# A change to a kernel

A Trainium2 kernel in raw Bass. Each change is traced through the code before it is run; then its result is given, and at the end why.

## The inputs

From the reference program:

~~~python
D_MODEL = 1024
BATCH = 1
SEQ = 128
DEPTH = 2
DEC_BATCH = 1
DEC_SEQ = 256
PAST_LEN = 128
GRID_W = 64
EPS = 1e-6
CONV_CH = 512
CONV_WIDTH = 31
N_Q_HEADS = 8
N_KV_HEADS = 2
Q_PER_KV = N_Q_HEADS // N_KV_HEADS
HEAD_DIM = 128
Q_BLOCK = 128
ROPE_THETA = 10000.0
ATTN_WIDTH = N_Q_HEADS * HEAD_DIM
KV_WIDTH = N_KV_HEADS * HEAD_DIM
IN0_WIDTH = 2 * CONV_CH + ATTN_WIDTH + 2 * KV_WIDTH
OUT0_WIDTH = CONV_CH + ATTN_WIDTH
SPLIT0 = [CONV_CH, 2 * CONV_CH, 2 * CONV_CH + ATTN_WIDTH, 2 * CONV_CH + ATTN_WIDTH + KV_WIDTH]
RET_HEADS = 8
RET_DK = 128
RET_DV = 256
RET_CHUNK = 128
RET_QK_WIDTH = RET_HEADS * RET_DK
RET_V_WIDTH = RET_HEADS * RET_DV
IN1_WIDTH = 2 * RET_QK_WIDTH + 3 * RET_V_WIDTH
SPLIT1 = [RET_QK_WIDTH, 2 * RET_QK_WIDTH, 2 * RET_QK_WIDTH + RET_V_WIDTH, 2 * RET_QK_WIDTH + 2 * RET_V_WIDTH]
N_GROUPS = 4
EXPERTS_PER_GROUP = 4
N_EXPERTS = N_GROUPS * EXPERTS_PER_GROUP
EXPERT_FF = 512
TOP_K = 2
~~~

The reference program's inputs, by name, type and shape:

~~~text
x_prompt: float32 [1, 128, 1024]
x_sample: float32 [1, 256, 1024]
cache_k0: float32 [1, 2, 128, 128]
cache_v0: float32 [1, 2, 128, 128]
state_ret_fwd1: float32 [1, 8, 128, 256]
state_ret_bwd1: float32 [1, 8, 128, 256]
c: float32 [1, 1024]
c_ctx: float32 [1024]
norm_mix_g0: float32 [1024]
mod_w0: float32 [1024, 6144]
mod_b0: float32 [6144]
in_w0: float32 [1024, 2560]
conv_w0: float32 [31, 512]
conv_b0: float32 [512]
conv_norm_g0: float32 [512]
conv_norm_b0: float32 [512]
q_norm_g0: float32 [128]
k_norm_g0: float32 [128]
out_w0: float32 [1536, 1024]
norm_ffn_g0: float32 [1024]
moe_grp_w0: float32 [1024, 4]
moe_grp_b0: float32 [4]
moe_rtr_w0: float32 [4, 1024, 4]
moe_rtr_b0: float32 [4, 4]
moe_w_gate0: float32 [16, 1024, 512]
moe_w_up0: float32 [16, 1024, 512]
moe_w_down0: float32 [16, 512, 1024]
norm_mix_g1: float32 [1024]
mod_w1: float32 [1024, 6144]
mod_b1: float32 [6144]
in_w1: float32 [1024, 8192]
ret_decay_fwd1: float32 [8]
ret_decay_bwd1: float32 [8]
out_w1: float32 [2048, 1024]
norm_ffn_g1: float32 [1024]
moe_grp_w1: float32 [1024, 4]
moe_grp_b1: float32 [4]
moe_rtr_w1: float32 [4, 1024, 4]
moe_rtr_b1: float32 [4, 4]
moe_w_gate1: float32 [16, 1024, 512]
moe_w_up1: float32 [16, 1024, 512]
moe_w_down1: float32 [16, 512, 1024]
final_norm_g: float32 [1024]
~~~

## The kernel

This version passes the check below. Parts that the changes do not touch are left out, as marked.

~~~python
from contextlib import ExitStack
import numpy as np
import concourse.bass as bass
from concourse import mybir
F32 = mybir.dt.float32
I32 = mybir.dt.int32
U32 = mybir.dt.uint32
ALU = mybir.AluOpType
ACT = mybir.ActivationFunctionType
AX = mybir.AxisListType.X
P = 128
D = 1024
KD = D // P
# ... lines 14 to 17 left out
NSLOT = 8
# ... lines 19 to 32 left out
RH, DK, DV = 8, 128, 256
NG, EG, NE = 4, 4, 16
PAIRS = NE // 2
FF = 512
CAP = 64
# ... lines 38 to 40 left out
DIRECT = PAIRS - 2
BY_ROWS = (4, 5)
UROWS = 2 * OVC
YROWS = (DIRECT + MORE) * P
# ... lines 45 to 49 left out
C_DF, C_DB, C_MF, C_MB = 462, 590, 718, 846
# ... lines 51 to 54 left out
C_ALL = 1643
# ... lines 56 to 61 left out
def plan_retention():
# ... lines 63 to 65 left out
        return [("out", j, i) for i in range(a, b)]
    e = jobs("q0", "k0") + [("gate", 0, 0)] + jobs("v0") + [("turn", 0, 0)] + jobs("f0", "b0")
    f = jobs("v1", "f1", "b1")
    e += [("A", 0, 0)] + f[0:2] + [("B", 0, 0)] + f[2:4] + [("A", 1, 0)] + f[4:6] + [("C", 0, 0)] + f[6:7]
    e += [("B", 1, 0)] + f[7:9]
    f = jobs("v2", "f2", "b2")
    e += [("A", 2, 0)] + [("C", 1, 0)] + outs(0, 0, 6) + [("B", 2, 0)] + f[0:2] + [("A", 3, 0)] + f[2:4]
    e += [("C", 2, 0)] + f[4:5] + [("B", 3, 0)] + f[5:9] + [("C", 3, 0)]
    e += jobs("q1", "k1") + outs(1, 0, 3) + [("turn", 1, 0)]
    v, f = jobs("v3"), jobs("f3", "b3")
    e += [("A", 4, 0)] + outs(1, 3, 6) + [("B", 4, 0)] + v[0:1] + [("A", 5, 0)] + v[1:2] + [("C", 4, 0)] + v[2:3]
    e += [("B", 5, 0)] + f[0:1] + [("A", 6, 0)] + f[1:2] + [("C", 5, 0)] + f[2:3] + [("B", 6, 0)]
    e += f[3:5] + [("A", 7, 0)] + f[5:6] + outs(2, 0, 3) + [("B", 7, 0)] + outs(2, 3, 6)
    e += [("C", 6, 0)] + [("half", 3, i) for i in range(3)] + [("C", 7, 0)] + outs(3, 0, 6)
    return e
RET = plan_retention()
MODS_BEHIND = [[(0, 4)], [(0, 5)], [(0, 6), (0, 7)], [(0, 8)], [(0, 9), (0, 10)], [(0, 11)], [(1, 0), (1, 1)], [(1, 2)], [(1, 3)]]
MODS_BEHIND = [[("mod", l, c) for l, c in m] for m in MODS_BEHIND]
MODS_ATTENTION = [("mod", 1, c) for c in range(MODS, 3 * MODS)]
PRE_TAPS, QK_TAPS = 7, 4
def plan_taps():
    left, order, prior = {}, [], None
    for n in range(3 * TAPS):
        for b in range(3):
            if n == PRE_TAPS * b:
                left[b] = 0
        b = min((b for b in left if left[b] < TAPS), key=lambda b: (b == prior, left[b], b))
        order.append((b, left[b]))
        left[b] += 1
        prior = b
    return order
# ... lines 97 to 113 stand in the diff
    def put(kind, layer, chunks, slots):
        for i, c in enumerate(chunks):
            STREAM.append((kind, layer, c))
            PLACE.append(slots[i % len(slots)])
    use = [("mod", 0, c) for c in range(MODS)] + [("in", 0, 0), ("in", 0, 1)]
    for n in range(3 * TT):
        use += [("in", 0, 2 + n // TT)] + MODS_BEHIND[n]
    use += MODS_ATTENTION + [("out", 0, c) for c in (1, 2, 0)]
    first = sorted(set(use), key=use.index)
    done = {key: max(n for n, k in enumerate(use) if k == key) for key in first}
    held = [None] * 5
    for key in first:
        i = min(range(5), key=lambda i: -1 if held[i] is None else done[held[i]])
        held[i] = key
        put(key[0], key[1], [key[2]], [i])
    put_moe(0)
    seen = []
    for kind, step, _ in RET:
        key = ("in", 1, step) if kind == "job" else ("out", 1, step) if kind == "out" else None
        if key and key not in seen:
            seen.append(key)
    for n, (kind, layer, c) in enumerate(seen):
        put(kind, layer, [c], [TERMS if n == len(seen) - 1 else (3, 0)[n % 2]])
    put_moe(1)
plan_stream()
INDEX = {key: i for i, key in enumerate(STREAM)}
USES = [sum(PLACE[j] == PLACE[i] for j in range(i)) for i in range(len(STREAM))]
BEFORE = [max([j for j in range(i) if PLACE[j] == PLACE[i]], default=None) for i in range(len(STREAM))]
JOBS = {}
for _c, _k in ((0, CB), (1, CB), (2, TT), (3, TT), (4, TT)):
    for _t in range(_k):
# ... lines 145 to 177 left out
def unit_counts(l, p):
    n, d = OVS * (PAIRS * l + p), OVS * (2 * l + max(p - DIRECT, 0))
# ... lines 180 to 188 left out
JOB_EVENTS = [e for e in RET if e[0] == "job"]
OUT_EVENTS = [e for e in RET if e[0] == "out"]
SHARED = [use for e in RET for use in bank_uses(e)]
ROPES = [e for e in JOB_EVENTS if e[1][0] in "qk" and e[2] > 0]
UNTIL = {e: n for n, e in enumerate(SHARED)}
COPIED = [e for e in JOB_EVENTS if e[2] == 0 or e[1] in PLAIN or (e[1][0] in "fb" and e[2] == 2)]
COPY_NO = {e: n + 1 for n, e in enumerate(COPIED)}
OUT_NO = {e: n + 1 for n, e in enumerate(OUT_EVENTS)}
ROPE_NO = {e: n + 1 for n, e in enumerate(ROPES)}
ROPED = {e: sum(r in RET[:RET.index(e)] for r in ROPES) for e in OUT_EVENTS}
LAST_JOB = JOBS[(1,) + JOB_EVENTS[-1][1:]]
def backbone_kernel(nc, x_in, cst, par, fgain, cache_k, cache_v, st_in, mod_w, in_w, out_w, w_gate,
                    w_up, w_down, y_out, new_k, new_v, st_out):
    with ExitStack() as ctx:
        def sb(name, shape, dt=F32):
            return ctx.enter_context(nc.sbuf_tensor(name, shape, dt))[:]
        def sem(name):
            return ctx.enter_context(nc.semaphore(name))
        PS = ctx.enter_context(nc.psum_tensor("PS", [P, 8, 512], F32))
        ring = sb("ring", [P, NRING * SLOT])
        x = sb("x", [P, TT, D])
        hT = sb("hT", [P, KD, NT])
        gate_row = sb("gate_row", [P, 2, D])
        C = sb("C", [P, C_ALL])
        V = sb("V", [P, V_ALL])
        cond = sb("cond", [P, KD, 32])
        modc = sb("modc", [P, 2, 48, 2])
        gain = sb("gain", [P, 4, KD, 2])
        stat = sb("stat", [P, 64])
        counts = sb("counts", [P, PAIRS], I32)
# ... lines 219 to 224 stand in the diff
        eps = C[:, C_EPS:C_EPS + 1]
        iota_cap = C[:, C_IOTA:C_IOTA + CAP]
        def slot(i):
            if i < NRING:
                return ring[:, i * SLOT:(i + 1) * SLOT]
            o = LOW + (i - NRING) * SLOT
            return area[:, o:o + SLOT]
        def cutter(*areas):
            left = [[a, 0, n] for a, n in areas]
            def take(*shape):
                n = int(np.prod(shape))
                a = next(a for a in left if a[1] + n <= a[2])
                v = a[0][:, a[1]:a[1] + n]
                a[1] += n
                if len(shape) == 1:
                    return v
                names = "abcd"[:len(shape)]
                return v.rearrange(f"p ({' '.join(names)}) -> p {' '.join(names)}", **dict(zip(names, shape)))
            return take
        hd = [nc.dram_tensor(f"hd{l}", [NT, D], F32).ap() for l in range(2)]
        yd = nc.dram_tensor("yd", [YROWS + OVS * UROWS, D], F32).ap()
        m = cutter((area, LOW))
        ysb, sgate, rs, key, lg = m(D), m(FF), m(10, TT), m(TT, 16), m(TT, 20)
        m(1776 - D - FF - 10 * TT - 36 * TT)
        h, G, hid, hidT = m(TT, D), m(2, D), m(FF), m(4, P)
        sel, sel_ov = m(TT, P), m(TT, P)
        gd, ge, cd, oh, es, o1, o2 = (m(TT, 4) for _ in range(7))
        em, mem7, ke = m(TT, 16), m(2 * TT + 1, 16), m(TT, 16)
        mem = mem7[:, TT:2 * TT, :]
        row, cntf, pre, brows = m(2, TT), m(PAIRS), m(PAIRS), m(NE)
        wl, wl2, there = m(TT, 4), m(TT, 4), m(2, TT)
        xn = h
        parts = ysb[:, 0:NT].rearrange("p (a b) -> p a b", a=TT)
        diag_f = G.rearrange("p a b -> p (a b)").rearrange("p (c k j) -> p c k j", c=2, k=KD)
        hc = cutter((hT.rearrange("p a b -> p (a b)"), KD * NT))
        gT, gT_ov, y_ov = hc(KD, P), hc(KD, P), hc(D)
        over = y_ov[:, 0:TT * NE * OVS].rearrange("p (a b) -> p a b", b=OVS)
        more = y_ov[:, 512:512 + PAIRS * OVS].rearrange("p (a b) -> p a b", b=OVS)
        tri = y_ov[:, 640:640 + PAIRS * PAIRS].rearrange("p (a b) -> p a b", b=PAIRS)
# ... lines 264 to 272 stand in the diff
        vv = a0(4, KH, HD)
        kT = a0(KH, 4, P)
        kc = a0(KH, HD)
        qT, ctap = a0(QH, NT), a0(2, CVN)
        oT = slot(5)[:, 0:QH * NT].rearrange("p (a b) -> p a b", a=QH)
        diag_0 = slot(5)[:, 0:2 * D].rearrange("p (c k j) -> p c k j", c=2, k=KD)
        tm = tmp2.rearrange("p a b c -> p (a b c)")
        squares = slot(5)[:, 2 * D:2 * D + 4 * HD]
        qk_cos, qk_sin = (slot(5)[:, 3 * D + 512 * i:3 * D + 512 * i + 512].rearrange("p (a t n) -> p a t n", a=2, t=2)
                          for i in range(2))
        sig = tm[:, 0:CB * NT].rearrange("p (a b) -> p a b", a=CB)
        pr = tm[:, 0:3 * NT].rearrange("p (a b) -> p a b", a=3)
        prT = tm[:, 3 * NT:5 * NT].rearrange("p (a b) -> p a b", a=2)
        z = qk.rearrange("p a b c -> p (a b c)")[:, 0:TT * CONV].rearrange("p (a b) -> p a b", a=TT)
        aT = apad.rearrange("p a b -> p (a b)")[:, 0:CB * NT].rearrange("p (a b) -> p a b", a=CB)
        s45 = cutter((ring[:, 4 * SLOT:6 * SLOT], 2 * SLOT))
        sg1, v1 = [s45(2, TT, 512)], [s45(TT, 512)]
        k1T, q1T = s45(4, NT), s45(4, NT)
        s6, s7 = cutter((slot(6), SLOT)), cutter((slot(7), SLOT))
        term = slot(TERMS).rearrange("p (a k n) -> p a k n", a=4, k=4)
        hsum = slot(SUMS)[:, 0:4 * 512].rearrange("p (a k n) -> p a k n", a=4, k=4)
        products = slot(SUMS)[:, 4 * 512:5 * 512]
        masks, ktok, kd = s6(RH, 2, P), s6(TT, 512), s6(4, P)
        v1.append(s7(TT, 512))
        st0, st1, smask = s7(2, 2, DV), s7(2, DV), s7(2, TT, P)
        a1 = cutter((area, LOW))
        yr, dec = a1(TT, 2, DV), a1(5, 2 * RH)
        a1(1776 - TT * 2 * DV - 10 * RH)
        sg1.append(a1(2, TT, 512))
        mixT, mix, stout, rtmp = a1(4, NT), a1(TT, DV), a1(2, DV), a1(2, 512)
        qtok = yr.rearrange("p a b c -> p a (b c)")
        smask_v = smask.rearrange("p a b c -> p (a b c)").rearrange("p (a b) -> p a b", a=TT)
# ... lines 305 to 311 stand in the diff
            "sumsq", "rms", "xn_ready", "xnT_mm", "hT_dve", "hT_act", "x_ready"))
        diag_ready, gate_mm, gate_copied, proj_mm, out_slot, out_mm, out_add = map(sem, (
            "diag_ready", "gate_mm", "gate_copied", "proj_mm", "out_slot", "out_mm", "out_add"))
        sig_done, glu_done, qk_copied, qk_sq, qk_rms, qk_ready, qkT_mm, qkT_copied = map(sem, (
            "sig_done", "glu_done", "qk_copied", "qk_sq", "qk_rms", "qk_ready", "qkT_mm", "qkT_copied"))
        s_mm, s_max, exp_done, pr_ready, prT_mm, prT_copied, o_mm, o_copied, kv_out = map(sem, (
            "s_mm", "s_max", "exp_done", "pr_ready", "prT_mm", "prT_copied", "o_mm", "o_copied", "kv_out"))
        pad_zero, conv_pool, conv_dve, ln_mm, ln_var, ln_std, z_ready, zT_mm, aT_ready = map(sem, (
            "pad_zero", "conv_pool", "conv_dve", "ln_mm", "ln_var", "ln_std", "z_ready", "zT_mm", "aT_ready"))
        router_part, router_copied = sem("router_part"), sem("router_copied")
        router_mm, route_d, route_e, mem_ready, rank_mm, counts_ready, hback_mm, h_copied = map(sem, (
            "router_mm", "route_d", "route_e", "mem_ready", "rank_mm", "counts_ready", "hback_mm", "h_copied"))
        sel_ready, idx_mm, idx_ready, h_stored, gath_mm, gath_copied, egate_mm, eup_mm, silu_done, hid_ready = map(sem, (
            "sel_ready", "idx_mm", "idx_ready", "h_stored", "gath_mm", "gath_copied", "egate_mm", "eup_mm", "silu_done",
            "hid_ready"))
        hidT_mm, hidT_copied, down_mm, y_copied, pair_stored, rows_ready, y1_scaled = map(sem, (
            "hidT_mm", "hidT_copied", "down_mm", "y_copied", "pair_stored", "rows_ready", "y1_scaled"))
        early_ready = sem("early_ready")
        rest_loaded = sem("rest_loaded")
        in_half = sem("in_half")
        half_ready, half_sq = sem("half_ready"), sem("half_sq")
        qk_inv = sem("qk_inv")
        hsum_ready, term_ready, prod_mm, sums_done = map(sem, ("hsum_ready", "term_ready", "prod_mm", "sums_done"))
        prod_copied = sem("prod_copied")
        yd_filled, combined, selw_ready, selT_mm, selT_copied, y_gated, scat_mm, x_added = map(sem, (
            "yd_filled", "combined", "selw_ready", "selT_mm", "selT_copied", "y_gated", "scat_mm", "x_added"))
        g_loaded = [sem("g_loaded0"), sem("g_loaded1")]
        y1_back, y2_back = ([sem(f"y{i}_back{t}") for t in range(TT)] for i in (1, 2))
        expert_free = [sem("gate_free"), sem("up_free"), sem("down_free")]
        gate_half, up_half, down_half = map(sem, ("gate_half", "up_half", "down_half"))
        ov_pe, ov_act, ov_dve, ov_key, ov_stored = map(sem, ("ov_pe", "ov_act", "ov_dve", "ov_key", "ov_stored"))
        ov_picks = sem("ov_picks")
        dec_ready, mask_exp, mask_ready, job_copied, rope_done, turn_mm, turn_copied = map(sem, (
            "dec_ready", "mask_exp", "mask_ready", "job_copied", "rope_done", "turn_mm", "turn_copied"))
        kd_ready, rA_mm, smask_ready, st1_ready, rB_mm, yr_ready, yr_sq, yr_rms, mix_ready = map(sem, (
            "kd_ready", "rA_mm", "smask_ready", "st1_ready", "rB_mm", "yr_ready", "yr_sq", "yr_rms", "mix_ready"))
        mixT_mm, mixT_copied, stout_ready, state_out = map(sem, ("mixT_mm", "mixT_copied", "stout_ready", "state_out"))
        st_loaded = [sem("st_loaded0"), sem("st_loaded1")]
        y_ready, y_stored, fg_loaded = sem("y_ready"), sem("y_stored"), sem("fg_loaded")
        dve_chain, pool_chain = sem("dve_chain"), sem("pool_chain")
        def target(step):
            part = int(step[1])
            dst = sg1[part % 2][:, "fb".index(step[0]), :, :] if step[0] in "fb" else {
                "q": qtok, "k": ktok, "v": v1[part % 2]}[step[0]]
            return dst.rearrange("p a b -> p (a b)")
        def need(eng, s, value):
            if not isinstance(value, int) or value > 0:
                eng.wait_ge(s, value)
        def cols(t):
            return slice(t * P, (t + 1) * P)
# ... lines 362 to 368 stand in the diff
            return slot(PLACE[i]).rearrange("p (k n) -> p k n", n=MODW if kind == "mod" else D if wide else 512)
        def released(eng, i):
            kind, l, c = STREAM[i]
            if kind == "mod":
                eng.wait_ge(mod_mm, 12 * l + c + 1)
            elif kind == "in":
                eng.wait_ge(proj_mm, JOBS[(l, c, CB - 1 if l == 0 and c < 2 else TT - 1)])
            elif kind == "out" and l == 0:
                s = [1, 2, 0].index(c)
                eng.wait_ge(out_slot if s < 2 else out_mm, s + 1 if s < 2 else 6)
            elif kind == "out":
                eng.wait_ge(out_mm, 6 + OUT_NO[("out", c, 5)])
            else:
                eng.wait_ge(expert_free[c % 6 // 2], 2 * (PAIRS * l + c // 6) + c % 2 + 1)
        block = ctx.enter_context(nc.Block())
        @block.sync
        def _(sp):
            def fill(i, src):
                sp.dma_start(slot(PLACE[i]), src).then_inc(ring_loaded[PLACE[i]], 16)
            def free(i):
                if BEFORE[i] is not None:
                    released(sp, BEFORE[i])
            def expert(l, c):
                return (w_gate, w_up, w_down)[c % 6 // 2][l][c // 6 * 2 + c % 2]
            def kept(l, k):
                if l == 0 and k == 5:
                    sp.wait_ge(out_slot, 2)
                elif l == 0 and k > 5:
                    sp.wait_ge(o_mm, 2 * TT)
                    sp.wait_ge(kv_out, 64)
                    sp.wait_ge(conv_pool, 1)
                elif l == 1 and k == SUMS:
                    sp.wait_ge(proj_mm, LAST_JOB)
                    sp.wait_ge(sums_done, 6 * len(STEPS1) - 4)
                elif l == 1 and k == 4:
                    sp.wait_ge(mix_ready, 6)
                    sp.wait_ge(rB_mm, TT * 6)
                elif l == 1 and k == 6:
                    sp.wait_ge(rA_mm, 3 * RH)
                    sp.wait_ge(smask_ready, RH)
                    sp.wait_ge(kd_ready, RH)
                elif l == 1 and k > 4:
                    sp.wait_ge(rB_mm, TT * RH)
                    sp.wait_ge(yr_sq, RH)
            sp.dma_start(V[:, 0:V_EARLY], par[:, 0:V_EARLY]).then_inc(par_loaded, 16)
            sp.dma_start(C[:, 0:C_EARLY], cst[:, 0:C_EARLY]).then_inc(par_loaded, 16)
            for t in range(TT):
                sp.dma_start(x[:, t, :], x_in[t * P:(t + 1) * P, :]).then_inc(x_loaded[t], 16)
            for i, (kind, l, c) in enumerate(STREAM):
                if i == 2:
                    sp.dma_start(slot(PLACE[MODS])[:, 0:SLOT // 2], in_w[0][0][:, 0:SLOT // 2]).then_inc(in_half, 16)
                if i == MODS:
                    sp.dma_start(slot(PLACE[i])[:, SLOT // 2:], in_w[0][0][:, SLOT // 2:]).then_inc(ring_loaded[PLACE[i]], 16)
                    sp.dma_start(V[:, V_EARLY:], par[:, V_EARLY:]).then_inc(rest_loaded, 16)
                    sp.dma_start(C[:, C_EARLY:], cst[:, C_EARLY:]).then_inc(rest_loaded, 16)
                    continue
                if kind != "moe":
                    free(i)
                    if kind == "mod":
                        src = mod_w[l][c]
                    elif kind == "in":
                        src = in_w[l][c if l == 0 else STEP_CHUNK[c[0]] + int(c[1])]
                    else:
                        src = out_w[l][c]
                    if PLACE[i] == TERMS and l == 1 and kind == "out":
                        sp.wait_ge(proj_mm, LAST_JOB)
                    fill(i, src)
                else:
                    if c == 0:
                        sp.wait_ge(x_ready, TT * (2 * l + 1))
# ... lines 439 to 444 stand in the diff
                    free(i)
                    fill(i, expert(l, c))
            sp.wait_ge(expert_free[2], 4 * PAIRS - 2)
            sp.dma_start(fg, fgain).then_inc(fg_loaded, 16)
            for t in range(TT):
                sp.wait_ge(y_ready, t + 1)
                sp.dma_start(y_out[t * P:(t + 1) * P, :], h[:, t, :]).then_inc(y_stored, 16)
            sp.wait_ge(y_stored, 16 * TT)
        @block.tensor
        def _(pe):
            def first_modulation(h, part):
                i = INDEX[("mod", 0, 2 * h + part)]
                arrived(pe, i)
                if h and part == 0:
                    pe.wait_ge(mod_copied, 1)
                w = slot(PLACE[i]).rearrange("p (k b n) -> p k b n", k=4, b=2)
                for kk in range(4):
                    for b in range(2):
                        j = 2 * b + kk % 2
                        mm = pe.matmul(PS[32 * j:32 * j + 32, FIRST_MOD, :], cond[:, 4 * part + kk, :], w[:, kk, b, :],
                                       start=part == 0 and kk < 2, stop=part == 1 and kk >= 2)
                mm.then_inc(mod_mm, 1)
            def first_columns(h):
                pe.wait_ge(mod_copied, h + 1)
                for i in range(4):
                    o = 16 * h + 4 * i
                    mm = pe.matmul(PS[:, FIRST_COLS, o:o + 4], modrow[:, 1 - h, i * P:(i + 1) * P],
                                   C[:, C_SEL4:C_SEL4 + 4], start=True, stop=True)
                mm.then_inc(mod_col_mm, 1)
            def columns(l, g):
                pe.wait_ge(mod_copied, g + 2)
                for i in range(4):
                    o = ((g % 3) * 4 + i) * 8
                    mm = pe.matmul(PS[:, MOD_COLS[l], o:o + 8], modrow[:, g % 2, i * P:(i + 1) * P],
                                   C[:, C_SEL8:C_SEL8 + 8], start=True, stop=True)
# ... lines 480 to 660 left out
            conv_back(0)
            out0(1)
            conv_back(1)
            conv_back(2)
            out0(2)
            def experts(l):
                s = 2 * l + 1
                norm_turn(s)
                for kk in range(2):
                    for j in range(4):
                        o = V_RW + 160 * l + 20 * (4 * kk + j)
                        mm = pe.matmul(PS[32 * j:32 * j + 32, 3, 0:NT], V[:, o:o + 32], hT[:, 4 * kk + j, :],
                                       start=kk == 0, stop=kk == 1)
                mm.then_inc(router_part, 1)
                pe.wait_ge(router_copied, l + 1)
                for t in range(TT):
                    mm = pe.matmul(PS[:, 2, 20 * t:20 * t + 20], parts[:, t, :], C[:, C_SEL20:C_SEL20 + 20],
                                   start=True, stop=True)
                mm.then_inc(router_mm, 1)
                back_to_h(s, 1)
                back_to_h(s, 2)
                pe.wait_ge(mem_ready, l + 1)
                for v in range(TT + 1):
                    mm = pe.matmul(PS[:, 3, 0:64], ones if v else C[:, C_UPPER:C_UPPER + P],
                                   mem7[:, TT - v:TT - v + 4, :].rearrange("p a b -> p (a b)"), start=v == 0, stop=v == TT)
                mm.then_inc(rank_mm, 1)
                pe.wait_ge(h_copied, 6 * l + 6)
                base = PAIRS * l
                def here(c):
                    i = INDEX[("moe", l, c)]
# ... lines 691 to 696 stand in the diff
                    pe.wait_ge(early_ready, rows_count(l, p))
                    for t in range(TT):
                        mm = pe.matmul(PS[:, 7, p:p + 1], sel_ov[:, t, :], C[:, C_TOK + t:C_TOK + t + 1],
                                       start=t == 0, stop=t == TT - 1)
                    mm.then_inc(idx_mm, 1)
                def turn_tokens(p, half):
                    pe.wait_ge(g_loaded[rows_buffer(l, p)], rows_landed(l, p))
                    for i in range(4):
                        k = 4 * half + i
                        mm = pe.transpose(PS[:, 2 + half, i * P:(i + 1) * P], G[:, rows_buffer(l, p), k * P:(k + 1) * P], ident)
                    mm.then_inc(gath_mm, 1)
                def next_tokens(p, half):
                    if p + 1 < BY_ROWS[l]:
                        if half == 0:
                            pe.wait_ge(sel_ready, sel_count(l, p + 1))
                        gather(half, sel).then_inc(gath_mm, 1)
                    elif p + 1 < PAIRS:
                        turn_tokens(p + 1, half)
                def up(j, p, half_mm):
                    W = [[], []]
                    for half in range(2):
                        w = here(6 * p + 2 * j + half)
                        if j == 0:
                            pe.wait_ge(gath_copied, 2 * (base + p) + half + 1)
                        for k in range(4):
                            for e in range(2):
                                mm = pe.matmul(PS[64 * e:64 * e + 64, j, :], gT[:, 4 * half + k, 64 * e:64 * e + 64],
                                               w[e][k], start=half == 0 and k == 0, stop=half == 1 and k == 3)
                        if half == 0:
                            mm.then_inc(half_mm, 1)
# ... lines 727 to 759 left out
                def scatter(p, n):
                    t, half = BACK[n]
                    return pe.matmul(PS[:, BACK_BANK[p - DIRECT][n], :], selT[:, t, :],
# ... lines 763 to 779 left out
                def unit(p, a, b, c, e, W):
# ... lines 781 to 787 left out
                    if p >= DIRECT:
                        pe.wait_ge(x_added, 6 * (2 * l + p - DIRECT) + 6)
                    up_few(0, W[0:2]).then_inc(ov_pe, 1)
                    up_few(1, W[2:4]).then_inc(ov_pe, 1)
                    if p >= DIRECT:
                        pe.wait_ge(ov_dve, c + 1)
                        turn_picks(sel_ov).then_inc(ov_pe, 1)
                    pe.wait_ge(ov_dve, c + (1 if p < DIRECT else 2))
# ... lines 796 to 800 left out
                    if p >= DIRECT:
# ... lines 802 to 810 left out
                def pair(p):
                    g, direct = base + p, p >= DIRECT
                    a, b, c, _, e = unit_counts(l, p)
                    da, db, dc = STEPS[direct]
                    d = 2 * l + p - DIRECT
# ... lines 816 to 841 left out
                    need(pe, y_copied, 2 * (DIRECT * l + min(p, DIRECT)))
                    need(pe, ov_act, b)
                    W += down(p)
                    if direct:
                        pe.wait_ge(selT_copied, d + 1)
                        if p == DIRECT:
# ... lines 848 to 855 left out
                    with pe.Else():
# ... lines 857 to 860 left out
                        else:
                            pe.wait_ge(y_copied, 2 * (DIRECT * l + p) + 2)
# ... lines 863 to 903 left out
            for ev in RET:
# ... lines 905 to 951 left out
                elif kind == "turn":
# ... lines 953 to 955 left out
                    pe.wait_ge(rope_done, ROPE_NO[("job", f"k{a}", 2)])
# ... lines 957 to 979 left out
                elif kind == "B":
# ... lines 981 to 983 left out
                    need(pe, mixT_copied, 2 * sum(e[0] == "C" for e in RET[:RET.index(ev)]))
# ... lines 985 to 997 left out
                elif kind == "C":
                    pe.wait_ge(mix_ready, a + 1)
                    if a == RH - 2:
                        pe.wait_ge(yr_ready, TT * RH)
# ... lines 1002 to 1009 left out
        def _(act):
# ... lines 1011 to 1022 left out
            def norm_stats(s, t):
# ... lines 1024 to 1031 left out
                act.activation(stat[:, 4 + t:5 + t], stat[:, t:t + 1], ACT.Sqrt, bias=eps, scale=1.0 / D).then_inc(rms, 1)
            def last_stats(s):
# ... lines 1034 to 1037 left out
                act.activation(stat[:, 13:14], stat[:, 12:13], ACT.Identity, bias=eps, scale=1.0 / D).then_inc(half_sq, 1)
                act.wait_ge(x_ready, TT * s)
                act.activation(xn[:, 2, 512:D], x[:, 2, 512:D], ACT.Square, accum_out=stat[:, 2:3]).then_inc(sumsq, 1)
                act.wait_ge(half_sq, 2 * l + 2)
                act.wait_ge(sumsq, TT * s + 3)
                act.activation(stat[:, 6:7], stat[:, 2:3], ACT.Sqrt, bias=stat[:, 13:14], scale=1.0 / D).then_inc(rms, 1)
# ... lines 1044 to 1167 left out
            def experts(l):
# ... lines 1169 to 1191 left out
                def unit(p, a, b, at, stored, n, bound):
# ... lines 1193 to 1201 left out
                    if p >= DIRECT:
# ... lines 1203 to 1205 left out
                    if p < DIRECT:
# ... lines 1207 to 1219 left out
                def pair(p):
                    g, direct = base + p, p >= DIRECT
                    a, b, c, o, _ = unit_counts(l, p)
                    da, db, dc = STEPS[direct]
                    d = 2 * l + p - DIRECT
# ... lines 1225 to 1257 left out
                    else:
                        need(act, pair_stored, 16 * (DIRECT * l + p))
# ... lines 1260 to 1263 left out
                        act.wait_ge(y_copied, 2 * (DIRECT * l + p) + 2)
# ... lines 1265 to 1329 left out
            for d in range(2):
                for h0, pc in ((0, (0, 1)[d]), (1, (2, 3)[d])):
                    act.activation(dec[:, h0, d * RH:(d + 1) * RH], lgam[:, d * RH:(d + 1) * RH], ACT.Exp,
                                   scale=C[:, C_POS + pc:C_POS + pc + 1])
            act.activation(dec[:, 2, :], lgam, ACT.Exp, scale=float(P)).then_inc(dec_ready, 1)
            for a in range(RH):
                for d in range(2):
                    o = (C_DF, C_DB)[d]
                    i = act.activation(masks[:, a, d, :], C[:, o:o + P], ACT.Exp, scale=lgam[:, d * RH + a:d * RH + a + 1])
                i.then_inc(mask_exp, 1)
            spare = k1T.rearrange("p a b -> p (a b)")[:, 0:TT * DV].rearrange("p (a b) -> p a b", a=TT)
            for ev in RET:
# ... lines 1342 to 1382 left out
                elif kind == "B":
                    if a == RH - 1:
                        preload(ACT.Sqrt)
                    act.wait_ge(yr_ready, TT * a + TT)
                    for t in range(TT):
                        for d in range(2):
                            out = (spare if a == RH - 1 else mix, smask_v)[d][:, t, :]
# ... lines 1390 to 1394 left out
                elif kind == "C":
# ... lines 1396 to 1406 left out
                    if a + 2 < RH:
                        act.wait_ge(st1_ready, a + 1)
                        load_state(a + 2)
            act.wait_ge(state_out, 32 * RH)
# ... lines 1411 to 1415 left out
        def _(pool):
# ... lines 1417 to 1430 left out
            def experts(l):
# ... lines 1432 to 1445 left out
                pool.wait_ge(pair_stored, 16 * DIRECT * (l + 1))
                pool.wait_ge(ov_stored, 32 * OVS * DIRECT * (l + 1) + 16)
                pool.wait_ge(expert_free[2], 2 * (base + DIRECT))
# ... lines 1449 to 1454 left out
            for i in range(MORE):
                pool.dma_start(yd[(DIRECT + i) * P:(DIRECT + i + 1) * P, :], C[:, 0:D]).then_inc(yd_filled, 16)
            experts(0)
            for a in range(RH):
                pool.wait_ge(mask_exp, a + 1)
                i = pool.tensor_tensor(masks[:, a, :, :], masks[:, a, :, :],
                                       C[:, C_MF:C_MF + 2 * P].rearrange("p (a b) -> p a b", a=2), ALU.mult)
                i.then_inc(mask_ready, 1)
            pool.wait_ge(dec_ready, 3)
            for a in range(RH):
                step = f"k{a // 4}"
                pool.wait_ge(job_copied, COPY_NO[("job", step, 0)])
                pool.wait_ge(rope_done, ROPE_NO[("job", step, 2)])
                need(pool, rA_mm, 3 * a)
                for i, (t, d) in enumerate(((0, 0), (0, 1), (1, 0), (2, 1))):
                    o = (a % 4) * P
                    w = pool.tensor_scalar(kd[:, i, :], ktok[:, t, o:o + P], dec[:, 1, d * RH + a:d * RH + a + 1],
# ... lines 1472 to 1475 left out
        def _(dve):
# ... lines 1477 to 1513 left out
            def scaled(s, t):
# ... lines 1515 to 1520 left out
                else:
                    dve.scalar_tensor_tensor(h[:, t, :], x[:, t, :], stat[:, 8 + t:9 + t], fg, ALU.mult,
                                             ALU.mult).then_inc(y_ready, 1)
            def norm(s, ahead=0):
# ... lines 1525 to 1532 left out
                for t in range(ahead, 2):
# ... lines 1534 to 1587 left out
            for i in range(2):
                g = V[:, V_QKG + HD * i:V_QKG + HD * i + HD]
                dve.tensor_tensor(qk_cos[:, i], C[:, C_COS:C_COS + 2 * P].rearrange("p (t n) -> p t n", t=2),
                                  g.unsqueeze(1).to_broadcast([P, 2, P]), ALU.mult)
                for t in range(2):
                    sin, out = (v.rearrange("p (x y j) -> p x y j", x=2, y=2)
                                for v in (C[:, C_SIN + P * t:C_SIN + P * t + P], qk_sin[:, i, t, :]))
# ... lines 1595 to 1677 left out
            def experts(l):
# ... lines 1679 to 1691 left out
                desc = C[:, C_DESC:C_DESC + 4].unsqueeze(1).to_broadcast(t4)
                earlier = C[:, C_EARLIER:C_EARLIER + 16].rearrange("p (e j) -> p e j", e=4).unsqueeze(1).to_broadcast(t44)
# ... lines 1694 to 1701 left out
                ahead = ke.rearrange("p t (e j) -> p t e j", e=4)
                dve.tensor_tensor(em4, other, own, ALU.is_gt)
                link(dve.tensor_tensor(ahead, other, own, ALU.is_equal))
                link(dve.tensor_tensor(ahead, ahead, earlier, ALU.mult))
                link(dve.tensor_tensor(ahead, ahead, em4, ALU.add))
                link(dve.tensor_reduce(cd, ahead, AX, ALU.add))
# ... lines 1708 to 1714 left out
                def picks(p, dst):
                    keys = key[:, :, 2 * p:2 * p + 2].unsqueeze(3).to_broadcast([P, TT, 2, CAP])
                    places = iota_cap.unsqueeze(1).unsqueeze(1).to_broadcast([P, TT, 2, CAP])
                    return dve.tensor_tensor(dst.rearrange("p t (e c) -> p t e c", e=2), keys, places, ALU.is_equal)
                def weighted(p, pick):
                    o = 2 * (p - DIRECT)
                    pick = pick.rearrange("p t (e c) -> p t e c", e=2)
                    return dve.tensor_tensor(pick, pick, wl[:, :, o:o + 2].unsqueeze(3).to_broadcast([P, TT, 2, CAP]), ALU.mult)
                def weighted_few(p):
                    o = 2 * (p - DIRECT)
# ... lines 1725 to 1749 left out
                steps = C[:, C_STEP:C_STEP + OVS]
# ... lines 1751 to 1754 left out
                link(dve.tensor_tensor(tri, pre.unsqueeze(1).to_broadcast([P, PAIRS, PAIRS]),
                                       C[:, C_TRI:C_TRI + PAIRS * PAIRS].rearrange("p (a b) -> p a b", a=PAIRS), ALU.mult))
                link(dve.tensor_reduce(pre, tri, AX, ALU.add))
                link(dve.scalar_tensor_tensor(brows.rearrange("p (a b) -> p a b", b=2),
                                              pre.unsqueeze(2).to_broadcast([P, PAIRS, 2]), float(UROWS),
                                              C[:, C_E64:C_E64 + NE].rearrange("p (a b) -> p a b", b=2), ALU.mult, ALU.add))
# ... lines 1761 to 1763 left out
                land = C[:, C_LAND:C_LAND + 2 * OVS].rearrange("p (e u) -> p e u", e=2)
# ... lines 1765 to 1774 left out
                kept = 2 * DIRECT
# ... lines 1776 to 1798 left out
                def add(p, n):
                    t, half = BACK[n]
                    c = slice(half * 512, half * 512 + 512)
                    return dve.tensor_tensor(x[:, t, c], x[:, t, c], PS[:, BACK_BANK[p - DIRECT][n], :], ALU.add)
                def pair(p):
                    g, direct, last = base + p, p >= DIRECT, p == PAIRS - 1
                    a, b, c, _, e = unit_counts(l, p)
                    d = 2 * l + p - DIRECT
# ... lines 1807 to 1810 left out
                    if p + 1 <= DIRECT:
# ... lines 1812 to 1814 left out
                        elif p + 1 == DIRECT:
# ... lines 1816 to 1833 left out
                    if p == DIRECT:
                        dve.wait_ge(gate_copied, 4 * s + 4)
                        dve.wait_ge(pair_stored, 16 * DIRECT * (l + 1))
                        dve.wait_ge(ov_stored, 32 * OVS * DIRECT * (l + 1) + 16)
# ... lines 1838 to 1936 left out
            def roped(ev):
                _, a, b = ev
                src = (qtok if a[0] == "q" else ktok)[:, b, :].rearrange("p (a b) -> p a b", a=4)
                need(dve, rope_done, ROPE_NO[ev] - 1)
                rope(rtmp[:, 0, :].rearrange("p (a b) -> p a b", a=4), rtmp[:, 1, :].rearrange("p (a b) -> p a b", a=4),
                     src, 4, C[:, C_COS + P * (b - 1):C_COS + P * b],
                     C[:, C_SIN + P * (b - 1):C_SIN + P * b]).then_inc(rope_done, 1)
# ... lines 1944 to 1978 left out
            ahead = {0: ("job", "f1", 1), 1: ("job", "b1", 2), 2: ("job", "v2", 1), 3: ("job", "b2", 1), 4: ("A", 5, 0),
                     5: ("A", 6, 0), 6: ("out", 2, 0)}
            order = list(RET)
            for a, ev in ahead.items():
                order.remove(("C", a, 0))
                order.insert(order.index(ev), ("C", a, 0))
            for ev in order:
# ... lines 1986 to 1995 left out
                elif kind == "out":
# ... lines 1997 to 2001 left out
                    need(dve, rope_done, ROPED[ev])
# ... lines 2003 to 2006 left out
                    if a == 3 and half:
                        i.then_inc(x_ready, 1)
                        dve.wait_ge(x_ready, 6 + t + 1)
                        if t == 1:
                            dve.wait_ge(state_out, 32 * RH)
# ... lines 2012 to 2018 left out
                elif kind == "A":
                    dve.wait_ge(rA_mm, 3 * a + 1)
                    dve.wait_ge(mask_ready, a + 1)
# ... lines 2022 to 2028 left out
                    for d in range(2):
                        i = dve.scalar_tensor_tensor(st1[:, d, :], st0[:, a % 2, d, :], dec[:, 2, d * RH + a:d * RH + a + 1],
                                                     PS[:, 5, d * DV:(d + 1) * DV], ALU.mult, ALU.add)
                    i.then_inc(st1_ready, 1)
                elif kind == "B":
                    need(dve, mix_ready, a)
                    for t in range(TT):
                        own, state = ((6, None), (7, 3), (4, 5))[t]
                        dve.wait_ge(rB_mm, TT * a + t + 1)
                        if t == 0:
                            dve.tensor_copy(yr[:, 0].rearrange("p a b -> p (a b)"), PS[:, own, :]).then_inc(yr_ready, 1)
                            continue
                        for d in range(2):
                            c = slice(d * DV, (d + 1) * DV)
                            j = mark(dve.tensor_scalar(yr[:, t, d, :], PS[:, state, c],
                                                       dec[:, 0, d * RH + a:d * RH + a + 1], None, ALU.mult))
# ... lines 2045 to 2047 left out
                elif kind == "C":
# ... lines 2049 to 2062 left out
def shape_constants():
# ... lines 2064 to 2069 left out
    c[:, C_DF:C_DF + P] = np.maximum(i[None, :] - i[:, None], 0)
# ... lines 2071 to 2090 left out
    c[:, C_POS] = i + 1
    c[:, C_POS + 1] = P - i
    c[:, C_POS + 2] = P - 1 - i
    c[:, C_POS + 3] = i
    c[:, C_EPS] = EPS
    for t in range(TT):
        c[:, C_TOK + t] = t * P + i
    c[:, C_E64:C_E64 + NE] = np.arange(NE) * CAP - 1
    c[:, C_DESC:C_DESC + 4] = np.arange(4, 0, -1)
    c[:, C_EARLIER:C_EARLIER + 16] = np.tril(np.ones((4, 4)), -1).reshape(-1)
    c[:, C_STEP:C_STEP + OVS] = CAP + np.arange(OVS) * OVC
    c[:, C_LAND:C_LAND + 2 * OVS] = OVC
    c[:, C_LAND] = CAP
    c[:, C_TRI:C_TRI + PAIRS * PAIRS] = np.tril(np.ones((PAIRS, PAIRS)), -1).reshape(-1)
    return c
def kernel(**inputs):
    import numpy as _np
    import concourse.bacc as _bacc
    from concourse import mybir as _mybir
    from concourse.bass_utils import run_bass_kernel_spmd as _run
    a = {k: _np.asarray(v) for k, v in inputs.items()}
    def chunks(v):
        return v.reshape(-1, P).T
    rows = [chunks(a["mod_b0"]), chunks(a["mod_b1"])]
    rows += [chunks(a[n]) for n in ("norm_mix_g0", "norm_ffn_g0", "norm_mix_g1", "norm_ffn_g1")]
    rows.append(_np.stack([a["c_ctx"], a["c"][0]]).reshape(2, KD, P).transpose(2, 1, 0).reshape(P, 2 * KD))
    rows += [chunks(a[n]) for n in ("conv_b0", "conv_norm_g0", "conv_norm_b0")]
    rows.append(a["conv_w0"].reshape(TAPS, CB, P).transpose(2, 1, 0).reshape(P, CB * TAPS))
    for l in range(2):
        w = _np.concatenate([a[f"moe_grp_w{l}"], a[f"moe_rtr_w{l}"].transpose(1, 0, 2).reshape(D, NE)], axis=1)
        rows.append(w.reshape(KD, P, 20).transpose(1, 0, 2).reshape(P, KD * 20))
# ... lines 2122 to 2128 stand in the diff
        return nc.dram_tensor(name, v.shape, _mybir.dt.from_np(v.dtype), kind="ExternalInput").ap()
    def made(name, shape):
        return nc.dram_tensor(name, shape, _mybir.dt.from_np(_np.dtype("float32")), kind="ExternalOutput").ap()
    xs = _np.concatenate([a["x_prompt"][0], a["x_sample"][0]])
    args = [given("x_in", xs), given("cst", shape_constants()), given("par", _np.concatenate(rows, axis=1)),
            given("fgain", _np.broadcast_to(a["final_norm_g"], (P, D))),
            given("cache_k", a["cache_k0"][0]), given("cache_v", a["cache_v0"][0]),
            [given("st_f", a["state_ret_fwd1"][0]), given("st_b", a["state_ret_bwd1"][0])]]
    def slots(w, rows, columns):
        r, n = w.shape[0] // rows, w.shape[1] // columns
        w = w.reshape(r, rows // P, P, n, columns).transpose(3, 0, 2, 1, 4)
        return w.reshape(n * r, P, rows // P * columns)
    def pair_halves(w, k, columns):
        w = w.reshape(PAIRS, 2, 2, k, P, columns).transpose(0, 2, 4, 1, 3, 5)
        return w.reshape(2 * PAIRS, P, 2 * k * columns)
    def first_modulation(w):
        w = w[:, 0:2 * D].reshape(2, 4, P, 2, 2, 512).transpose(4, 0, 2, 1, 3, 5)
        return w.reshape(MODS, P, 4 * D)
    mods = [slots(a[f"mod_w{l}"], 256, 2048) for l in range(2)]
    mods[0] = _np.concatenate([first_modulation(a["mod_w0"]), mods[0][MODS:]])
    args.append([given(f"mod_w{l}", mods[l]) for l in range(2)])
    for n, rows, columns in (("in_w", D, 512), ("out_w", 512, D)):
        args.append([given(f"{n}{l}", slots(a[f"{n}{l}"], rows, columns)) for l in range(2)])
    for n, rows, columns in (("moe_w_gate", D, FF), ("moe_w_up", D, FF), ("moe_w_down", FF, D)):
        args.append([given(f"{n}{l}", pair_halves(a[f"{n}{l}"], rows // (2 * P), columns)) for l in range(2)])
    args += [made("y_out", (NT, D)), made("new_k", (KH, P, HD)), made("new_v", (KH, P, HD)),
             [made("new_st_f", (RH, DK, DV)), made("new_st_b", (RH, DK, DV))]]
    backbone_kernel(nc, *args)
    r = _run(nc, [arrays], core_ids=[0]).results[0]
    y = r["y_out"]
    return (y[None, 0:P], y[None, P:NT], r["new_k"][None], r["new_v"][None], r["new_st_f"][None], r["new_st_b"][None])
~~~

## The check

Each version is built for the chip and then run in the instruction-level simulator with its race detector on. The run must end, and the outputs must be finite and agree with the reference within bounds. A version can fail by a data race, a semaphore race, a deadlock, NaN or inf, wrong values, a read of memory that it has not written, or a refusal by the build. The simulator fills memory that was never written with NaN and refuses most reads of bytes that still belong to an earlier tile. The race detector takes semaphore waits and drains, with what follows from them, as order. Queue order serves between TensorE's matmuls and transposes, except in the row-tile case below; on another engine it does not order a compute instruction's write after an earlier compute instruction's read, whatever the distance. It also counts as data races, when nothing orders them, two engines on one PSUM bank and 32-partition quadrant, reads included; two matmuls from different row tiles of one tiling mode into one bank and quadrant; and two Pool instructions in which different Q7 cores both read or both write the same 16 partitions, the cores being counted from each operand's start partition. A wait on an engine's compute instruction covers its earlier compute instructions. Most reads of SBUF or PSUM bytes last written under another tensor's name are refused, padding included.

## Change 1, to the kernel above

~~~diff
--- before.py
+++ after.py
@@ -97,17 +97,18 @@
 TAP_ORDER = plan_taps()
 STREAM, PLACE = [], []
 MOE_SLOTS = ((2, 3, 6, 7, 4, 0, 5, 1), (4, 6, 2, 0, 5, 7, 3, 1))
-APART = NSLOT
-LANDING = 6 * DIRECT - 2
+APART, ONCE = NSLOT, NSLOT + 1
+LANDING = (6 * DIRECT - 2, 6 * DIRECT - 3)
 TERMS, SUMS = 1, 2
 HALF = 256
-def moe_slots(order):
-    n = len(order)
-    return [order[(c if c < LANDING + n else c + 1) % n] for c in range(6 * PAIRS - 1)]
+def moe_slots(layer):
+    order, n = MOE_SLOTS[layer], NSLOT
+    return [order[(c if c < LANDING[layer] + n else c + 1) % n] for c in range(6 * PAIRS - 1 - layer)]
 def put_moe(layer):
-    places = dict(zip(range(1, 6 * PAIRS), moe_slots(MOE_SLOTS[layer])))
-    places[0] = APART
-    for c in [*range(1, NSLOT + 1), 0, *range(NSLOT + 1, 6 * PAIRS)]:
+    ahead = [*range(1, NSLOT + 1), *[NSLOT + 1] * layer, 0]
+    rest = [*range(1, NSLOT + 1), *range(NSLOT + 1 + layer, 6 * PAIRS)]
+    places = {0: APART, NSLOT + 1: ONCE, **dict(zip(rest, moe_slots(layer)))}
+    for c in [*ahead, *rest[NSLOT:]]:
         STREAM.append(("moe", layer, c))
         PLACE.append(places[c])
 def plan_stream():
@@ -219,6 +220,7 @@
         idx = sb("idx", [P, PAIRS], U32)
         idx2 = sb("idx2", [P, 2, TT], U32)
         brow = sb("brow", [P, PAIRS], I32)
+        spare_slot = sb("spare_slot", [P, 3 * D])
         AREA = LOW + 2 * SLOT
         area = sb("area", [P, AREA])
         ident, ones = C[:, C_ID:C_ID + P], C[:, C_ONE:C_ONE + P]
@@ -264,9 +266,9 @@
         gT_few = gT_ov.rearrange("p a b -> p (a b)")[:, NT:NT + KD * UROWS].rearrange("p (a b) -> p a b", a=KD)
         selT = gT_ov.rearrange("p a b -> p (a b)")[:, 0:NT].rearrange("p (a b) -> p a b", a=TT)
         ygate = [ysb, y_ov]
-        back = [slot(MOE_SLOTS[l][LANDING % NSLOT]).rearrange("p (a b) -> p a b", a=4) for l in range(2)]
+        back = [slot(MOE_SLOTS[l][LANDING[l] % NSLOT]).rearrange("p (a b) -> p a b", a=4) for l in range(2)]
         y1, y2 = ([[back[l][:, c, :], back[l][:, 2 + c, :], G[:, c, :]] for l in range(2)] for c in range(2))
-        fg = slot(MOE_SLOTS[1][0])[:, 0:D]
+        fg = slot(MOE_SLOTS[1][-1])[:, 0:D]
         a0 = cutter((area, AREA))
         apad, cv, tmp2 = a0(CB, APAD), a0(CB, CVN), a0(2, HQK, HD)
         modrow, qk = a0(2, 512), a0(TT, HQK, HD)
@@ -305,7 +307,7 @@
         diag_1 = sg1[1].rearrange("p a b c -> p (a b c)")[:, 0:2 * D].rearrange("p (c k j) -> p c k j", c=2, k=KD)
         diags = [diag_0, diag_f, diag_1, diag_f]
         par_loaded, x_loaded, cache_loaded = sem("par_loaded"), [sem(f"x_loaded{t}") for t in range(TT)], sem("cache_loaded")
-        ring_loaded = [sem(f"ring_loaded{i}") for i in range(NSLOT + 1)]
+        ring_loaded = [sem(f"ring_loaded{i}") for i in range(NSLOT + 2)]
         cond_ready, mod_mm, mod_copied, mod_col_mm, mod_ready, gain_ready = map(sem, (
             "cond_ready", "mod_mm", "mod_copied", "mod_col_mm", "mod_ready", "gain_ready"))
         sumsq, rms, xn_ready, xnT_mm, hT_dve, hT_act, x_ready = map(sem, (
@@ -362,7 +364,7 @@
         def cnd(t):
             return 0 if t == 0 else 1
         def arrived(eng, i):
-            eng.wait_ge(ring_loaded[PLACE[i]], (32 if PLACE[i] == APART else 16) * (USES[i] + 1))
+            eng.wait_ge(ring_loaded[PLACE[i]], (32 if PLACE[i] in (APART, ONCE) else 16) * (USES[i] + 1))
         def wslot(i):
             kind, _, c = STREAM[i]
             wide = kind == "out" or (kind == "moe" and c % 6 >= 4)
@@ -439,6 +441,12 @@
                         for half, dst in enumerate((gate_row, G)):
                             sp.dma_start(dst.rearrange("p a b -> p (a b)"), expert(l, c)[:, half * 2 * D:(half + 1) * 2 * D]
                                          ).then_inc(ring_loaded[APART], 16)
+                        continue
+                    if PLACE[i] == ONCE:
+                        sp.wait_ge(mask_ready, RH)
+                        sp.wait_ge(rope_done, len(ROPES))
+                        sp.dma_start(spare_slot, expert(l, c)[:, 0:3 * D]).then_inc(ring_loaded[ONCE], 16)
+                        sp.dma_start(C[:, C_DF:C_DF + D], expert(l, c)[:, 3 * D:4 * D]).then_inc(ring_loaded[ONCE], 16)
                         continue
                     if c <= NSLOT:
                         kept(l, PLACE[i])
@@ -691,6 +699,10 @@
                     arrived(pe, i)
                     if PLACE[i] == APART:
                         return [[v.rearrange("p a b -> p (a b)")[:, 512 * k:512 * k + 512] for k in range(4)] for v in (gate_row, G)]
+                    if PLACE[i] == ONCE:
+                        w = [spare_slot[:, 512 * k:512 * k + 512] for k in range(6)]
+                        w += [C[:, C_DF + 512 * k:C_DF + 512 * k + 512] for k in range(2)]
+                        return [w[0:4], w[4:8]]
                     w, n = wslot(i), 2 if c % 6 >= 4 else 4
                     return [[w[:, n * e + k, :] for k in range(n)] for e in range(2)]
                 def token_rows(p):
@@ -2122,7 +2134,7 @@
     flat = [_np.concatenate([a[f"moe_grp_b{l}"], a[f"moe_rtr_b{l}"].reshape(-1)]) for l in range(2)]
     flat += [a["ret_decay_fwd1"], a["ret_decay_bwd1"], a["q_norm_g0"], a["k_norm_g0"]]
     rows += [_np.broadcast_to(v, (P, v.size)) for v in flat]
-    nc = _bacc.Bacc("TRN2", target_bir_lowering=False, num_devices=1)
+    nc = _bacc.Bacc("TRN2", target_bir_lowering=False, num_devices=1, dynamic_dma_scratch_size=4096)
     arrays = {}
     def given(name, v):
         arrays[name] = _np.ascontiguousarray(v)
~~~

### Trace

1. The hunks, in order.
   - Stream plan: adds place `ONCE` = 9, `LANDING` = (34, 33), `moe_slots(layer)` and a new order in `put_moe`.
   - `spare_slot`: a new SBUF tensor [128, 3072] fp32.
   - `back` uses `LANDING[l]`, and `fg` moves to `MOE_SLOTS[1][-1]`.
   - `ring_loaded`: 10 semaphores instead of 9.
   - `arrived`: 32 per use for `APART` and `ONCE`.
   - SP: a `ONCE` branch with two waits and two DMAs, into `spare_slot` and `C[:, 462:1486]`.
   - PE `here`: a `ONCE` view.
   - `Bacc(...)`: `dynamic_dma_scratch_size=4096`.

2. Layer 0 plan. `[NSLOT + 1] * 0` is empty, so `ahead` is 1..8, 0 and `rest` is 1..47. `places` first maps 9 to `ONCE`, but the later `dict(zip(rest, ...))` holds key 9 and overwrites it. `moe_slots(0)` has 47 entries and bound 34 + 8 = 42, as before. Layer 0 is unchanged.

3. Layer 1 plan. `ahead` is 1..8, 9, 0; `rest` is 1..8, 10..47, which is 46 entries against `range(48 - 1 - 1)` = 46. Index i holds chunk i+1 for i < 8 and chunk i+2 from 8 on. `rest[NSLOT:]` starts at 10, so no chunk is emitted twice. Index 8 (chunk 10) takes order[0] = slot 4, last held by chunk 1; `released` waits for `expert_free[0]` >= 2*8+1+1 = 18, chunk 1's own count. A middle one: index 20, chunk 22, takes order[4], formerly index 12, chunk 14. Each goes through `free(i)`.

4. Is the landing slot free when rows come back in layer 1? `LANDING[1]` = 33, 33 % 8 = 1, slot 6. Index 33 is chunk 35, the second down half of pair 5. Indices 41..45 use order[(c+1) % 8] = order[2..6], and index 40 uses order[0], so order[1] is not refilled. The pool waits `expert_free[2], 2 * (base + DIRECT)` = 28; chunk 35's count is 2*13+1+1 = 28. The slot is released before the landing. Slot 6 is also layer 0's landing slot (order[2] of the first tuple), inside `area` as before.

5. Is `fg` in a free slot? Pair 7's chunks 42..47 are indices 40..45, in order[0], [2], [3], [4], [5], [6]. order[7] = slot 1 was last used by index 39, chunk 41, the second down half of pair 6. Its count is 2*14+1+1 = 30, and SP waits `expert_free[2], 4 * PAIRS - 2` = 30 before the DMA. The old order[0] now holds chunk 42, so the move is needed, and it is right.

6. First fills of layer 1. Indices 0..7 still carry chunks 1..8 to the same slots, so `kept(1, k)` is called with the same slot numbers. Chunk 9 reaches the `ONCE` branch and `continue`s before `kept` and `free`. `slot(9)` would be outside the area, but `slot` is not called for it on SP, and `here` returns before `wslot`.

7. Layout of chunk 9. `pair_halves` gives columns e, k, 512 with k = 4: 4096 in all. `spare_slot` takes 0:3072, which is pieces 0..5; `C[:, 462:1486]` takes 3072:4096, pieces 6 and 7. `here` returns `[w[0:4], w[4:8]]`, so e = 1 gets pieces 4, 5 from `spare_slot` and 6, 7 from `C`. Chunk 9 is the up projection of pair 1, half 1, read as `w[e][k]` with [128, 512] moving operands, as `up` expects. The operands are fp32 in SBUF and 4-byte aligned. The reads use the tensor names that the DMAs wrote.

8. Semaphore of `ONCE`. Two DMAs add 16 each, and the only wait is 32*(0+1). The Trainium skill (DMA page) says only the full 16 of each transfer means its data landed; 32 needs both in full, so no partial mixture meets it. The list length `NSLOT + 2` = 10 covers index 9. The declared semaphores come to about 155, below the 256 on the core, of which some are reserved.

9. Are the overwritten columns of `C` dead? The known starts are DF 462, DB 590, MF 718, MB 846, ending at 974. The other 512 columns fit `C_COS` and `C_SIN`, 256 each, to 1486. The definitions are left out. A count supports it: identity, ones, upper, iota, selectors, positions, eps, tokens, E64, DESC, EARLIER and TRI give 588; the `C_STEP` and `C_LAND` tables add 3*`OVS`, and masks plus rope tables add 1024, near 1643 for `OVS` about 10. Exact placement rests on unseen lines, but the wait on `rope_done` matches that layout.

10. Readers of those columns. ACT reads DF and DB in the mask exponentials; the second of each head's two increments `mask_exp`, the pool waits for it, multiplies by `C_MF`/`C_MB` and increments `mask_ready`. SP waits `mask_ready` >= 8, so ACT and pool reads are covered. DVE rope adds `rope_done` once per event; q0, k0, q1, k1 times t = 1, 2 gives 8 = `len(ROPES)`. The layer 0 build of `qk_cos`/`qk_sin` is earlier on DVE, and a wait on an engine's compute instruction covers its earlier compute instructions.

11. Does the pool's DMA `yd[...] <- C[:, 0:D]` still read columns 462..1023? It is issued before `experts(0)` and adds to `yd_filled`. The wait on `yd_filled` is in left-out lines. Layer 0's later use of those `yd` rows needs the fills to have landed for its own DRAM order, and `mask_ready` comes from the pool after `experts(0)`. No printed line opposes the order, though the closing wait is not printed.

12. Can the new SP waits close a cycle? They stand after chunks 1..8 of layer 1. Among those, slot 6 needed `rA_mm` 24, slot 4 needed `mix_ready` 6 and `rB_mm` 18, and slot `SUMS` needed `LAST_JOB`. Masks and ropes are upstream of these and need no later weight. All layer 1 in/out fills are already issued. Chunk 0 then waits `x_ready` 9, which does not depend on chunk 9. No cycle.

13. Space. `spare_slot` adds 12,288 bytes per partition. The Trainium skill (SBUF page) gives a 16 KiB descriptor scratch; 16,384 - 4,096 = 12,288, an exact offset. The full total cannot be formed from printed lines, but the net change is zero if the argument sets that carveout. Is 4 KiB enough for descriptors? The hang page warns of too many descriptors for the carveout. The printed pool DMA moves 128 rows of 4 KiB, about 9 descriptors of 16 bytes per side and engine, so one fits easily. Left-out pool gathers are not decided here.

14. Weighing. Slots, counts, layout and release values all agree. The riskiest new access is the DMA into `C[:, C_DF:C_DF + D]`; `sp.wait_ge(mask_ready, RH)` and `sp.wait_ge(rope_done, len(ROPES))` close it. What remains is the unprinted constant placement, the `yd_filled` wait and the smaller scratch. The forecast is a pass.

Verdict before the run: it passes the check (chance of passing: 80 in 100).

### Result

The version passed the check. It also gave the right result on a Trainium2 chip.

## Why change 1 passed

A near version failed with a data race:

~~~text
RaceCondition: Single-core race (core 0)
WRITE(ring) without proper synchronization with prior op WRITE(ring) that updates ring_loaded4 to 288, but this WRITE only waited on ring_loaded4 >= 272. Both are SDMA packets (numbered per (queue, engine) ring, over the whole run, in the order their producers registered them): prior is packets on HWDGE queue of SP (qSPDynamicHW) engines 0,1,2,3,4,5,6,7,8,9,10,11,12,13,14,15 (#153 on engine 0); current is packets on HWDGE queue of SP (qSPDynamicHW) engines 0,1,2,3,4,5,6,7,8,9,10,11,12,13,14,15 (#159 on engine 0): same ring (engine 0), but no packet from #153 up to (not including) #159 carries  [cut]
[cut]
~~~

From that version to this one:

~~~diff
--- before.py
+++ after.py
@@ -269,5 +269,5 @@
         back = [slot(MOE_SLOTS[l][LANDING[l] % NSLOT]).rearrange("p (a b) -> p a b", a=4) for l in range(2)]
         y1, y2 = ([[back[l][:, c, :], back[l][:, 2 + c, :], G[:, c, :]] for l in range(2)] for c in range(2))
-        fg = slot(MOE_SLOTS[1][0])[:, 0:D]
+        fg = slot(MOE_SLOTS[1][-1])[:, 0:D]
         a0 = cutter((area, AREA))
         apad, cv, tmp2 = a0(CB, APAD), a0(CB, CVN), a0(2, HQK, HD)
~~~

The change could most easily have broken at the final-gain load, which must land in a ring slot already drained when SP has only passed `sp.wait_ge(expert_free[2], 4 * PAIRS - 2)`, value 30. That count is 2*14 + 1 + 1: pair 6's second down half, chunk 41.

Before the change chunk 41 sat at index 40, `order[0]` = slot 4, so `MOE_SLOTS[1][0]` was right. With chunk 9 moved to `ONCE`, layer 1's indices from 8 on hold chunk i + 2. Chunk 41 is now at index 39, `order[7]` = slot 1, and slot 4 takes chunk 42, pair 7's first gate half. `fg = slot(MOE_SLOTS[1][-1])` follows chunk 41 to slot 1, which nothing refills: indices 40 to 45 use `order[0]` and `order[2]` to `order[6]`.

The near version differs only in that line. Its message names a WRITE(ring) on slot 4 that raises `ring_loaded4` to 288, and a later WRITE that waited only for 272, one 16-count fill short. By the printed stream plan slot 4 is filled 18 times, 6 before the first expert layer, 6 in layer 0's experts and 6 in layer 1's, and the last fill is chunk 42; 18 * 16 is 288, so the prior write is chunk 42's fill. The later one is the `fgain` load, the only write to slot 4 after it. The deciding rule, from the message and the Trainium skill's DMA page, is that sharing SP's queue does not order a second write after the first; a wait for the first transfer's full completion count does.

The trace in hindsight. The forecast was right. Step 5 decided it: it put chunk 41 at index 39 in slot 1, matched the wait of 30 and said the old place now holds chunk 42, which is what the near version's message bears out. 

Step 9 rests on left-out constant placement, step 11 on an unprinted `yd_filled` wait, and step 13 on unseen pool gathers and on what the scratch argument does. The pass settles these for the check, and the chip run gave the right result with the smaller scratch. Step 14 named the load into `C` as the riskiest access; the near run shows the `fg` slot was at least as fragile.

To carry over. When one chunk is taken out of a rotating slot order, recompute by hand which slot each fixed-index alias names, and check that the wait before its load covers that slot's last fill and last reader.
